# A change to a kernel

A Trainium2 kernel in Tile. Each change is traced through the code before it is run; then its result is given, and at the end why.

## The inputs

From the reference program:

~~~python
D_MODEL = 1024
BATCH = 1
SEQ = 512
DEPTH = 2
N_MIXERS = 4
RMS_EPS = 1e-6
LN_EPS = 1e-5
NEG_INF = -1e30
BIG = 1e9
D_FF = -(-8 * D_MODEL // (3 * 256)) * 256
CONV_WIDTH = 31
NSA_HEAD_DIM = 64
NSA_HEADS = D_MODEL // NSA_HEAD_DIM
NSA_KV_GROUPS = 4
NSA_CMP_BLOCK = 32
NSA_CMP_STRIDE = 16
NSA_SLC_BLOCK = 64
NSA_TOP_N = 16
NSA_LOCAL_BLOCKS = 2
NSA_WINDOW = 512
NSA_Q_CHUNK = 32
NSA_PROJ = NSA_HEADS * NSA_HEAD_DIM + 6 * NSA_KV_GROUPS * NSA_HEAD_DIM + 3 * NSA_HEADS
ROPE_THETA = 500000.0
ROPE_DIMS = NSA_HEAD_DIM // 4
S5_GROUP = 16
S5_STATE = 64
S5_N_GROUPS = D_MODEL // S5_GROUP
POOL_WINDOWS = (2, 4, 8, 16)
POOL_GROUP = D_MODEL // len(POOL_WINDOWS)
kernel_name = 'hybrid_conv_nsa_s5_pool_trunk'
~~~

The reference program's inputs, by name, type and shape:

~~~text
x: float32 [1, 512, 1024]
positions: int32 [512]
norm_mix: float32 [2, 1024]
norm_ffn: float32 [2, 1024]
ffn_w_in: float32 [2, 1024, 5632]
ffn_w_out: float32 [2, 2816, 1024]
conv_w_in: float32 [1, 1024, 2048]
conv_b_in: float32 [1, 2048]
conv_w_dw: float32 [1, 31, 1024]
conv_b_dw: float32 [1, 1024]
conv_ln_g: float32 [1, 1024]
conv_ln_b: float32 [1, 1024]
conv_w_out: float32 [1, 1024, 1024]
nsa_w_in: float32 [1, 1024, 2608]
nsa_q_gain: float32 [1, 64]
nsa_k_gain: float32 [1, 3, 64]
nsa_cmp_pos: float32 [1, 2, 32, 64]
nsa_cmp_w1: float32 [1, 2, 2048, 64]
nsa_cmp_b1: float32 [1, 2, 64]
nsa_cmp_w2: float32 [1, 2, 64, 64]
nsa_w_out: float32 [1, 1024, 1024]
s5_lam_re: float32 [0, 64, 64]
s5_lam_im: float32 [0, 64, 64]
s5_log_step: float32 [0, 64]
s5_b_re: float32 [0, 64, 64, 16]
s5_b_im: float32 [0, 64, 64, 16]
s5_c_re: float32 [0, 64, 16, 64]
s5_c_im: float32 [0, 64, 16, 64]
s5_d: float32 [0, 1024]
s5_w_glu: float32 [0, 1024, 2048]
s5_b_glu: float32 [0, 2048]
pool_w: float32 [0, 4, 256, 256]
pool_scale: float32 [0, 1024]
~~~

## The kernel

This version passes the check below. Parts that the changes do not touch are left out, as marked.

~~~python
import math
from contextlib import ExitStack
import numpy as np
import concourse.bass as bass
import concourse.tile as tile
from concourse import mybir
from concourse._compat import with_exitstack
F32 = mybir.dt.float32
F32R = mybir.dt.float32r
BF16 = mybir.dt.bfloat16
I32 = mybir.dt.int32
AF = mybir.ActivationFunctionType
ALU = mybir.AluOpType
AX = mybir.AxisListType
PSUM = bass.MemoryType.PSUM
P = 128
T = 512
D = 1024
NK = 8
# ... lines 20 to 22 left out
TAPS = 31
# ... lines 24 to 29 left out
V_BA, V_BG, V_BDW, V_LNG, V_LNB = 32, 40, 48, 56, 64
# ... lines 31 to 34 left out
C_CADD = 128
C_CMUL = C_CADD + 256
NCST = C_CMUL + 128
N_MASK = 0
N_VM = 128
N_SEL = N_VM + 256
N_ST = N_SEL + 64
N_E = N_ST + 12
NNSA = N_E + 768
DVE_CONV = (0, 2, 3)
POOL_CONV = (1,)
# ... lines 46 to 58 stand in the diff
WARM0 = 10
WARMS = {"t": 2, "r": 5}
ROOT_AT = (8, 21)
LOW_LAG = 3
QV_ORDER = (0, 1, 2, 3, 4, 5, 6, 7, 8, 9)
VW = (304, 256)
NSA_HOOKS = ("", "", "a", "b", "", "", "", "lc")
Q_MID = {0: ("oa", "kz"), 1: ("ob",), 2: ("k0", "k1", "cm", "kr"), 4: ("s2", "qz", "m", "v3"), 5: ("qr",),
         6: ("s3", "v4"), 7: ("s4", "v5")}
Q_END = {0: ("ka",), 1: ("kc",), 2: ("k2", "k3", "v2"), 3: ("k4", "k5"), 4: ("qa",), 5: ("o",),
         7: ("p", "p0")}
VHOOKS = (((("s5", "p1"), "z1", (), ("zr", "z2")), (("p4", "p5", "p6"), (), (), ()),
           ((), (), (), ("p2", "p3", "p7"))),
          (((), (), "S0", "S1"), ("S2", "S3", ("S4", "p8"), "S5"), ((), "S6", "S7", ())))
EVAC_V = ((1, 3), (1, 3))
ATT = {
    "PE": "S03 f2:2 f11:2 f10:2 a S00 S02 S13 C:2 b S01 c S10 f01:1 f00:1 O2:2 O1:2 O3:2 O0:2 d S12 S11",
    "DVE": "a b R12:1 R11:1 R03 Ef11:2 R00 r12:1 R02 Ef10:2 c r10:1 R01 R13 r02 R10 L:3 d r00",
    "ACT": "X13:1 Ef2:2 X12:1 a b X10:1 c H:3 X11:1 X03 X00 X02 X01 d Ef01:1 Ef00:1",
# ... lines 78 to 82 left out
FFN_H = ((1, 1), (2, 2))
NREG = 4
NST = NF - NREG
# ... lines 86 to 98 left out
OUT_SUMS = ((2, 3, (2,)), (3, 3, (2, 0)), (5, 3, (2, 0, 1)), (6, 0, (2,)))
# ... lines 100 to 105 left out
def _two_pi_pieces():
    rest, out = 2.0 * math.pi, []
    for _ in range(4):
# ... lines 109 to 116 left out
def trunk(ctx: ExitStack, tc: tile.TileContext, A, out):
    nc = tc.nc
    cst = ctx.enter_context(tc.tile_pool(name="cst", bufs=1))
    xp = ctx.enter_context(tc.tile_pool(name="xp", bufs=1))
    wp = ctx.enter_context(tc.tile_pool(name="wp", bufs=3))
    tp = ctx.enter_context(tc.tile_pool(name="tp", bufs=2))
    hx = [ExitStack()]
    hps = [hx[0].enter_context(tc.tile_pool(name="hp", bufs=1, reuse_waits="tile"))]
    cnt = [0]
    def nm(s):
        cnt[0] += 1
        return f"{s}_{cnt[0]}"
# ... lines 129 to 171 left out
    raws, raw_dma, split, los = {}, {}, {}, set()
    pin = {}
    def after(a, b):
        if b is not None:
            tc.add_manual_dep(a.ins, b.ins.name, mybir.DependencyInfo(
                mybir.DependencyClass.NoSync, mybir.DependencyReason.DATA), reason="order")
        return a
    state = {"next": 0, "end": 18}
    hold = [False]
# ... lines 181 to 184 left out
    def w_dma(i, eng=None):
        if i in raws or i >= len(units):
            return
        ap, cols = units[i]
        t = wp.tile([P, 1024], F32, tag="wr", name=f"wr{i}")
        raw_dma[i] = parted(after((eng or nc.sync).dma_start(t[:, :cols], ap), state.get("behind")))
        raws[i] = t
    def w_hi(i):
        if i in split or i >= len(units):
            return
        w_dma(i)
        cols = units[i][1]
        hi = wp.tile([P, 1024], F32R, tag="wh", name=f"wh{i}", bufs=2)
        lo = wp.tile([P, 1024], F32R, tag="wl", name=f"wl{i}", bufs=2)
        state["wh"] = parted(after(nc.scalar.activation(hi[:, :cols], raws[i][:, :cols], AF.Copy), pin.get(AF)))
        split[i] = (hi, lo)
    def w_lo(i=None):
        i = state["next"] if i is None else i
        if i in los or i not in split:
            return
        cols = units[i][1]
        hi, lo = split[i]
        parted(after(nc.vector.tensor_tensor(lo[:, :cols], raws[i][:, :cols], hi[:, :cols], ALU.subtract), pin.get(ALU)))
        los.add(i)
# ... lines 209 to 231 left out
    cb = cx0.enter_context(tc.tile_pool(name="cb", bufs=1, side="right"))
    ph = cb.tile([P, NPH], F32, name="ph")
# ... lines 234 to 239 left out
    def v(col, n=1):
        return vec[:, col:col + n]
    ones1 = cst.tile([P, 1], F32, name="ones1")
    nc.gpsimd.memset(ones1, 1.0 / D)
    onesb = cst.tile([P, P], F32, name="onesb")
# ... lines 245 to 248 left out
        held(nc.tensor.matmul(ps, wh, xh, start=first, stop=False))
        held(nc.tensor.matmul(ps, wh, xl, start=False, stop=False))
        held(nc.tensor.matmul(ps, wl, xh, start=False, stop=last))
# ... lines 252 to 256 left out
        for _ in range(3):
# ... lines 258 to 267 left out
    def warm(ps, n, behind=None):
        for _ in range(n):
            after(nc.tensor.matmul(ps.rearrange("p (a b) -> p a b", a=4), zb,
                                   zb[:, None, :].to_broadcast([P, 4, P]), start=True, stop=True), behind)
    hh, hl = [None] * NK, [None] * NK
    def split_hi(m, gcol):
        hh[m] = hps[0].tile([P, T], F32R, tag=f"hh{m}", name=nm(f"hh{m}"))
        parted(nc.scalar.activation(hh[m], x[m], AF.Copy, scale=v(gcol + m)))
    def split_lo(m, gcol):
        hl[m] = hps[0].tile([P, T], F32R, tag=f"hl{m}", name=nm(f"hl{m}"))
# ... lines 278 to 292 left out
        ps = pool.tile([P, T], F32, tag=tag, name=nm("ssq"))
# ... lines 294 to 300 left out
    def norm_b(r, pool, tag):
        ps2 = pool.tile([P, T], F32, tag=tag, name=nm("rbc"))
        for t in range(4):
            held(nc.tensor.matmul(ps2[:, t * P:(t + 1) * P], r[:, t:t + 1].to_broadcast([P, P]), ident,
                                  start=True, stop=True))
        R = tp.tile([P, T], F32, tag="Rb", name=nm("Rb"), bufs=1)
        nc.scalar.activation(R, ps2, AF.Copy)
        return R
    def proj_start(pool, tag, xh, xl, hooks=None, pre=None, low_last=False):
        hooks = hooks or {}
        pss = [pool.tile([P, T], F32, tag=tag, name=nm("pp")) for _ in range(4)]
        if pre:
            pre(0)
        for i in range(4):
            wh, wl = next_w()
            for k2 in range(2):
                k = 2 * i + k2
                if pre and k + 1 < NK:
                    pre(k + 1)
                for m in range(4):
                    c = slice(k2 * T + m * P, k2 * T + (m + 1) * P)
                    if low_last:
                        first, last = k == 0, k == NK - 1
                        kept = tc.keep_in_program_order
                        kept(nc.tensor.matmul(pss[m], wh[:, c], xh[k], start=first, stop=False))
                        kept(nc.tensor.matmul(pss[m], wl[:, c], xh[k], start=False, stop=False))
                        if m < 3:
                            continue
                        for n in range(4):
                            c = slice(k2 * T + n * P, k2 * T + (n + 1) * P)
                            kept(nc.tensor.matmul(pss[n], wh[:, c], xl[k], start=False, stop=last))
                        continue
                    mm3(pss[m], wh[:, c], wl[:, c], xh[k], xl[k], k == 0, k == NK - 1)
                    if (k, m) in hooks:
                        hooks[k, m]()
                if k2 == 0:
                    w_lo()
# ... lines 338 to 362 stand in the diff
                kept = tc.keep_in_program_order
                kept(nc.tensor.matmul(ps, wh[:, c], xh[k], start=k == 0, stop=False))
                kept(nc.tensor.matmul(ps, wh[:, c], xl[k], start=False, stop=False))
                kept(nc.tensor.matmul(ps, wl[:, c], xh[k], start=False, stop=k == NK - 1))
            else:
                mm3(ps, wh[:, c], wl[:, c], xh[k], xl[k], k == 0, k == NK - 1)
            if k == 3:
                w_lo()
                if mid:
                    mid()
        return ps
    angles = [tc.dram_tile([P, T], F32, name=nm("angle")) for _ in range(2)]
    def rope_tables(new, follow):
        pos = new(I32)
        pf, n, sinT, cosT = (new(F32) for _ in range(4))
# ... lines 378 to 381 left out
        yield lambda: follow(nc.gpsimd.dma_start(pos, A["positions"].partition_broadcast(P)))
        yield g("tensor_copy", pf, pos)
        yield g("tensor_scalar", pf, pf, v(V_INVF), None, ALU.mult)
        yield g("tensor_scalar", n, pf, 1.0 / (2.0 * math.pi), big, ALU.mult, ALU.add)
        yield g("tensor_scalar", n, n, -big, None, ALU.add)
        for c in _two_pi_pieces():
            yield g("scalar_tensor_tensor", pf, n, -c, pf, ALU.mult, ALU.add)
        yield g("tensor_scalar", pf, pf, lim, -lim, ALU.min, ALU.max)
        yield lambda: (follow(nc.scalar.activation(sinT, pf, AF.Sin)), follow(nc.scalar.activation(n, pf, AF.Abs)),
                       follow(nc.scalar.activation(cosT, n, AF.Sin, bias=halfpi, scale=-1.0)))
        yield g("tensor_scalar", sinT, sinT, v(V_SGN), None, ALU.mult)
        yield lambda: (nc.gpsimd.dma_start(angles[0], cosT), nc.gpsimd.dma_start(angles[1], sinT))
    def conv_module():
        with ExitStack() as cx:
            cp = cx.enter_context(tc.tile_pool(name="cp", bufs=1, side="right"))
            ct = cx.enter_context(tc.tile_pool(name="ct", bufs=2, side="right"))
            pa = cx.enter_context(tc.tile_pool(name="pa", bufs=1, space=PSUM))
            px = ExitStack()
            pm = px.enter_context(tc.tile_pool(name="pm", bufs=4, space=PSUM))
            pc = px.enter_context(tc.tile_pool(name="pc", bufs=2, space=PSUM))
            warm(pc.tile([P, T], F32, tag="pc", name="warm"), WARM0)
            u = [cp.tile([P, 32 + T], F32, tag=f"u{i}", name=f"u{i}") for i in range(NK)]
            for i in range(NK):
                nc.gpsimd.memset(u[i][:, :32], 0.0)
            vch = [t[:, 32:] for t in u]
            vt = [None] * NK
            band = {}
            def load_band(j):
                t = cp.tile([P, 320, 16], F32, tag="bd", bufs=BAND_BUFS, name=f"bd{j}")
                for h in range(2):
                    tc.keep_in_program_order(nc.gpsimd.dma_start(t[:, 160 * h:160 * h + 160], A["bands"][j, :, 160 * h:160 * h + 160]))
                band[j] = t
            pend = [pm.tile([P, T], F32, tag="pm", name=nm("pp")) for _ in range(2)]
            pe = tc.keep_in_program_order
            hold[0] = True
            def square(k):
                pe(nc.scalar.activation(vch[k], x[k], AF.Square))
            def gather(a, b):
                pe(nc.vector.tensor_tensor(vch[a], vch[a], vch[b], ALU.add))
            for i in range(NK // 2):
                a, b = 2 * i, 2 * i + 1
                split_hi(a, V_NM0)
                if i == 3:
                    split_hi(b, V_NM0)
                    w_hi(i)
                else:
                    w_hi(i)
                    split_hi(b, V_NM0)
                split_lo(a, V_NM0)
                if i == 3:
                    split_lo(b, V_NM0)
                    w_lo(i)
                else:
                    w_lo(i)
                    split_lo(b, V_NM0)
                state["next"] += 1
                for k in range(i, i + 4):
                    w_dma(k)
                if i == 2:
                    load_tables()
                wh, wl = split[i]
                for w, z, k in (((wh, hh, a), (wh, hl, a), (wl, hh, a), (wh, hh, b), (wl, hh, b), (wh, hl, b)) if i < 3
                                else ((wh, hh, a), (wh, hh, b), (wh, hl, a), (wh, hl, b), (wl, hh, a), (wl, hh, b))):
                    for m in range(2):
                        c = slice(k % 2 * 256 + m * P, k % 2 * 256 + (m + 1) * P)
                        pe(nc.tensor.matmul(pend[m], w[:, c], z[k], start=k == 0 and w is wh and z is hh,
                                            stop=k == NK - 1 and z is (hh if w is wl else None) and i == 3))
            for k in range(6):
                square(k)
            w_hi(4)
            square(6)
            square(7)
            w_hi(5)
# ... lines 455 to 458 left out
            gather(0, 4)
            w_lo(4)
            gather(0, 6)
            gather(0, 7)
            w_lo(5)
            hold[0] = False
            acc = vch[0]
            held = ct.tile([P, 1], F32, name="held", bufs=1)
            tc.keep_in_program_order(nc.gpsimd.tensor_copy(held, hl[NK - 1][:, :1]))
            for n in range(BAND_BUFS):
                load_band(n)
# ... lines 470 to 535 stand in the diff
                        taps.pop(0)()
            def views():
                z = tc.dram_tile([8, P, 64], F32, name=nm("swap"))
                return z.rearrange("r p t -> p r t"), z.rearrange("r (c g) t -> (r c) g t", g=8)
            def conv_pe_load(i):
# ... lines 541 to 585 stand in the diff
            def ln_shift(i):
# ... lines 587 to 615 stand in the diff
                ce, q, n = sh["g", PE_CONV[j]]
                for g0 in range(0, 8, n):
# ... lines 618 to 626 stand in the diff
                ps = pm.tile([P, 4, 2, 2, 32], F32, tag="pm", name="lnrt")
                for b in range(4):
                    w = nc.tensor.transpose(ps[:, b].rearrange("p a b c -> p (a b c)"),
                                            rows[:, 2 * b:2 * b + 2].rearrange("p a t -> p (a t)"), ident)
                last["pe"] = w
                st = sh["st"] = ct.tile([P, 2, 4], F32, name="st4", bufs=1)
                nc.vector.tensor_reduce(st, ps[:, :, :, :, 0].rearrange("p t h e -> p e t h"), AX.X, ALU.add)
            def ln_rows():
                red = ct.tile([P, 64], F32, name="red", bufs=1)
                nc.vector.tensor_reduce(red, sh["G"].rearrange("p g t -> p t g"), AX.X, ALU.add)
                ps = pa.tile([P, 8], F32, tag="pst", name="lnpt", bufs=1)
                for o in range(2):
                    w = nc.tensor.matmul(ps[64 * o:64 * o + 64], red, ph[:, 32 + 8 * o:40 + 8 * o], start=True, stop=True)
                st = sh["st"]
                nc.vector.tensor_tensor(st, st, ps.rearrange("p (e b) -> p e b", e=2), ALU.add)
                mean, msq = st[:, 0], st[:, 1]
                def spread(z, tag):
                    pb = pa.tile([P, T], F32, tag=tag, name=nm("lnb"), bufs=1)
                    for b in range(4):
                        w = nc.tensor.matmul(by_phase(pb)[:, 2 * b:2 * b + 2], z[:, b:b + 1].to_broadcast([P, P]),
# ... lines 647 to 649 left out
                warm(sh["w"], WARMS["t"], w)
                var = ct.tile([P, 4], F32, name="var4", bufs=1)
                nc.vector.scalar_tensor_tensor(var, mean, -1.0, mean, ALU.mult, ALU.mult)
                nc.vector.tensor_tensor(var, var, msq, ALU.add)
                nc.vector.tensor_scalar(var, var, 0.0, LN_EPS, ALU.max, ALU.add)
                t = ct.tile([P, 4], F32, name="sd4", bufs=1)
                rs = ct.tile([P, 4], F32, name="rs4", bufs=1)
                nc.scalar.activation(t, var, AF.Sqrt)
                nc.vector.reciprocal(rs, t)
                nc.vector.scalar_tensor_tensor(t, rs, -0.5, rs, ALU.mult, ALU.mult)
                nc.vector.tensor_tensor(t, t, var, ALU.mult)
                sh["end"] = nc.vector.scalar_tensor_tensor(rs, t, 1.5, rs, ALU.add, ALU.mult)
                rb, w = spread(rs, "pa")
# ... lines 663 to 728 stand in the diff
            w_lo(18)
            rs, mr = ln_rows()
            px.close()
            po = cx.enter_context(tc.tile_pool(name="po", bufs=6, space=PSUM, reuse_waits="tile"))
            ah, al = [], []
            chain = {sh["end"].ins.engine: sh["end"]}
            def kept(z):
                chain[z.ins.engine] = after(z, chain.get(z.ins.engine))
                return z
            def ln_low(i):
                h_, l_, y = box[i]
                kept(nc.vector.tensor_tensor(l_, y, h_, ALU.subtract))
            def ln_out(i):
                if i in PE_CONV:
                    vch[i] = cp.tile([P, T], F32, tag="c", bufs=4, name=f"c{i}")
                    kept(nc.vector.tensor_tensor(by_phase(vch[i]), vt[i], by_phase(mr), ALU.subtract))
                else:
                    kept(nc.vector.tensor_tensor(vch[i], vch[i], mr, ALU.subtract))
                pin[ALU] = kept(nc.vector.tensor_tensor(vch[i], vch[i], rs, ALU.mult))
                y = ct.tile([P, T], F32, tag="A", bufs=3, name=f"lny{i}")
                if i == 0:
                    box["a"] = [cp.tile([P, NK, T], F32R, tag="bd", bufs=BAND_BUFS, name=f"a{s}") for s in range(2)]
                h_, l_ = (z[:, i, :] for z in box["a"])
                for z in (h_, y):
                    pin[AF] = kept(nc.scalar.activation(z, vch[i], AF.Silu, scale=v(V_LNG + i), bias=v(V_LNB + i)))
                box[i] = h_, l_, y
                ah.append(h_)
                al.append(l_)
                if i:
                    ln_low(i - 1)
                if i == NK - 1:
                    ln_low(i)
            box = {}
            pss = proj_start(po, "po", ah, al, pre=ln_out, low_last=True)
            state["behind"] = None
            pin.clear()
            acc = new_acc()
            follow = dict(chain) | {last["pool"].ins.engine: last["pool"]}
            def table(dt):
                return cp.tile([P, 8, 68], dt, tag="uf", bufs=len(PE_CONV), name=nm("tab")).rearrange(
                    "p a b -> p (a b)")[:, :T]
            tables = list(rope_tables(table, lambda z: after(z, follow[z.ins.engine])))
            for m in range(NK):
                ps = pss[m] if m < 4 else proj_tile(po, "po", ah, al)
                nc.vector.tensor_tensor(x[m], x[m], ps, ALU.add)
                finish_x(m, V_NF0, acc, nc.vector)
                for _ in range(3 if m > 2 else 0):
                    if tables:
                        tables.pop(0)()
            assert not tables
        return acc
    def ffn(acc, gnext, layer):
        gcol = (V_NF0, V_NF1)[layer]
        H = T // 2
        pe = tc.keep_in_program_order
        with ExitStack() as cx:
            fp = cx.enter_context(tc.tile_pool(name="fp", bufs=1, side="right", reuse_waits="tile"))
            ft = cx.enter_context(tc.tile_pool(name="ft", bufs=1, side="right", reuse_waits="tile"))
            pm = cx.enter_context(tc.tile_pool(name="fpm", bufs=6, space=PSUM, reuse_waits="tile"))
            pa = cx.enter_context(tc.tile_pool(name="fpa", bufs=2, space=PSUM, reuse_waits="tile"))
            so = cx.enter_context(tc.tile_pool(name="so", bufs=1, side="right", reuse_waits="tile"))
# ... lines 790 to 793 left out
            def norm_1():
                with tc.high_priority(offset=200):
                    box["r"] = norm_a(acc, pa, "pa")
                pin[ALU] = state["root"]
            def norm_2():
                box["R"] = norm_b(box["r"], pa, "pa")
            hold[0] = "pe"
            pss = proj_start(pm, "pm", hh, hl, {FFN_H[0]: norm_1, FFN_H[1]: norm_2})
            hold[0] = False
            pin.clear()
            R = box["R"]
# ... lines 805 to 818 left out
                    ys[f] = hps[0].tile([P, T], F32, tag=f"h{'hl'[k // NK]}{k % NK}", name=nm("y"))
# ... lines 820 to 856 left out
            S, S2, raw, part = {}, {}, {}, {}
# ... lines 858 to 864 left out
            def s_base(k, u, eng=None):
                p, q_, _ = OUT_SUMS[k]
                n = "S6" if p == 6 else "S"
                if k == 0 and u < 3:
                    sums[n, u] = so.tile([P, 2 * T], F32, tag="S", bufs=3, name=nm("So"))[:, :UC]
# ... lines 870 to 872 left out
            def s_more(k, u):
                p, _, qs = OUT_SUMS[k]
                pe(nc.gpsimd.dma_start(sums["S6" if p == 6 else "S", u], quarter(layer, qs[-1], u)[0], accum_op=ALU.add))
            def s_pre(n):
                if n < NST:
                    S[n] = so.tile([P, 2 * T], F32, tag="S", bufs=3, name=nm("S"))
# ... lines 879 to 906 left out
            def block(ps, w, k, o, wide, first, last):
                wh, wl = w
# ... lines 909 to 924 left out
            def bank():
                return pm.tile([P, T], F32, tag="pm", name=nm("st"))
# ... lines 927 to 942 left out
            def pair(n, prev):
                q = dict(n=n, a=bank())
                last = n == NST - 1
# ... lines 946 to 992 left out
                    mids.append(proj_tile(pm, "pm", fixed=True))
# ... lines 994 to 1006 left out
            hps[0] = hx[0].enter_context(tc.tile_pool(name="hp", bufs=1, reuse_waits="tile"))
# ... lines 1008 to 1013 left out
            pss, w = {}, next_w(False)
            def plain(w, blocks, k0=0):
                wh, wl = w
                for k, (m, f) in enumerate(blocks, k0):
                    if m not in pss:
                        pss[m] = bank() if m < 3 else pa.tile([P, T], F32, tag="pa", name=nm("st"))
# ... lines 1020 to 1033 left out
            def half(h, i, t):
# ... lines 1035 to 1069 left out
                hi = wp.tile([P, 1024], F32R, tag="wh", name=nm("soh"), bufs=2)
                lo = wp.tile([P, 1024], F32R, tag="wl", name=nm("sol"), bufs=2)
                pe(nc.scalar.activation(hi[:, :n], z, AF.Copy))
                return (hi, lo), lambda: pe(nc.vector.tensor_tensor(lo[:, :n], z, hi[:, :n], ALU.subtract))
            AD, B = {}, {}
# ... lines 1075 to 1101 left out
            todo = {}
            def at(key, *fs):
                todo.setdefault(key, []).extend(fs)
# ... lines 1105 to 1190 left out
    def nsa(acc, gnext):
# ... lines 1192 to 1199 left out
        def pool(cxx, name, bufs, **kw):
            return cxx.enter_context(tc.tile_pool(name=name, bufs=bufs, **kw))
# ... lines 1202 to 1232 left out
        def rs_a(ps, spread=True):
# ... lines 1234 to 1246 left out
            pt = p2.tile([P, 4, n], F32, tag="p2", name=nm("qat"))
# ... lines 1248 to 1265 left out
            py = p2.tile([P, T], F32, tag="p2", name=nm("qyt"))
# ... lines 1267 to 1277 left out
        p2 = pool(p2x, "ap2", 3, space=PSUM, reuse_waits="tile")
# ... lines 1279 to 1289 left out
        kr = [qk.tile([P, 16, 2, 32], F32, tag="S", name=f"kr{c}", bufs=3) for c in range(2)]
# ... lines 1291 to 1299 left out
        box = {}
        def norm_1():
            box["r"] = norm_a(acc, p2, "p2", epsa)
        def norm_2():
            box["R"] = norm_b(box["r"], p2, "p2")
# ... lines 1305 to 1311 left out
        pss = proj_start(px, "px", hh, hl, nsa_hooks())
        rt, R = box["r"], box["R"]
        def to_cmp(c, a):
            return kr[c][:, :, a, :].rearrange("p q n -> p n q")
        def cmp_move(c):
            kb[c] = qk.tile([P, 8, 2, 66], F32, tag="S", name=f"kb{c}", bufs=3)
            for par in range(2):
                nc.gpsimd.dma_start(kb[c][:, :, par, 64:], A["cpos"][:, c])
                for o in range(2):
                    src = kr[c][par * 64:par * 64 + 64].rearrange("p (q o) a n -> p q o (a n)", o=2)[:, :, o, :]
# ... lines 1322 to 1408 left out
            z = p2.tile([P, 65], F32, tag="p2", name=nm("z"))
# ... lines 1410 to 1435 left out
                pks = [p2.tile([P, DH], F32, tag="p2", name=nm("pk")) for _ in range(1 + c)]
# ... lines 1437 to 1465 left out
        fixed = [False]
        def kept(z):
            return tc.keep_in_program_order(z) if fixed[0] else z
        def q_pair(p):
# ... lines 1470 to 1484 left out
            def low(jj):
                z = own["l", jj] = qk.tile([P, T], F32R, tag="q2", name=nm("ql"), bufs=Q2B)
                kept(nc.vector.tensor_tensor(z, oT[2 * p + jj], own["h", jj], ALU.subtract))
                S = qk.tile([P, 1088], F32R, tag="S", name=nm("St"), bufs=3)
# ... lines 1489 to 1527 left out
            def sums():
# ... lines 1529 to 1532 left out
                r0 = 2 * (p % 2)
# ... lines 1534 to 1544 left out
            def part_hi():
                ph = q3[1].tile([P, T], F32R, tag="pch", name=nm("pch"))
                kept(nc.scalar.activation(ph, box["pct"], AF.Copy))
                pcT[p] = (ph,)
            def part_lo():
                ph, = pcT[p]
# ... lines 1551 to 1605 left out
        gates = ap_.tile([P, 4, 48], F32, name="gates")
        def v_mm(hf, wn, pst, k0, n, w, hooks):
            wh, wl = wn
            both = w > 256
            for t in range(4):
                for k in range(k0, k0 + n):
# ... lines 1612 to 1614 left out
                    sp = k == NK - 1 and (both or t % 2 == 1)
# ... lines 1616 to 1621 left out
                ends = hf == 0 and k0 + n == NK
# ... lines 1623 to 1668 left out
        def run(*zs):
            for z in zs:
                if isinstance(z, tuple):
                    run(*z)
                elif z in extra:
                    extra[z]()
# ... lines 1675 to 1681 left out
        def sigm():
            g2 = gates.rearrange("p a b -> p (a b)")
# ... lines 1684 to 1704 left out
        pv = pool(pvx, "apv", 1, space=PSUM, **rw)
# ... lines 1706 to 1709 left out
        def begin(j, par, br):
            n = 2 * j + br - 1
            U = dict(j=j, par=par, br=br)
# ... lines 1713 to 1715 left out
        def rows(U, t):
            if t == 0:
                return U["P0"]
            if "P" not in U:
                U["P"] = q3[(2 * U["j"] + U["br"] - 1) % 2].tile([P, 1280 - P], F32, tag="Pm", name=nm("Pm"), bufs=2)
            return U["P"][:, offs(t):offs(t) + P * (t + 1)]
        n_s = [0]
        def score_mm(U, t, V=None):
# ... lines 1724 to 1727 left out
            ps = pS[len(pS) > 1 and n_s[0] % 3 == 0].tile([P, T], F32, tag="S", name=nm("S"))
# ... lines 1729 to 1737 left out
        def score_max(U, t, V=None):
            for u in (U, V) if t == 0 else (U,):
                kept(nc.vector.tensor_tensor_reduce(rows(u, t), u.pop(("ps", t)), mask[:, T - P * (t + 1):],
                                                    rq[u["j"] // 4][:, t, 2 * (u["j"] % 4) + u["par"]:][:, :1],
                                                    3e38, ALU.add, ALU.min, u["mx"][:, t:t + 1]))
        def score_exp(U, t, V=None):
# ... lines 1744 to 1769 left out
            pt = box[f] = p2.tile([P, T], F32, tag="p2", name=nm("T"))
# ... lines 1771 to 1787 left out
        def compressed(j):
            o = ob[j] = (p2, pO)[j % 2].tile([P, T], F32, tag="O", name=nm("O"), bufs=1)
            o_left[j] = 8
            ph, pl = pcT[j // 2]
# ... lines 1792 to 1813 left out
        U = {}
# ... lines 1815 to 1821 left out
        def core(work):
# ... lines 1823 to 1830 left out
            for w in range(1, last_w + 1):
                for e, q in ATT.items():
                    for z in q.split():
                        z, _, lag = z.partition(":")
# ... lines 1835 to 1915 left out
        pvs = [pv.tile([P, T], F32, name=nm("pv")) for _ in range(2)]
# ... lines 1917 to 1923 left out
        fixed[0] = hold[0] = True
# ... lines 1925 to 1932 left out
        fixed[0] = hold[0] = False
# ... lines 1934 to 1978 left out
    ph = np.zeros((P, NPH), np.float32)
# ... lines 1980 to 2013 left out
        o["ph"][:, PH_B + 8 * n:PH_B + 8 * n + 8] = np.tile(bdw[i], (8, 1))
# ... lines 2015 to 2020 left out
        for ph in range(8):
# ... lines 2022 to 2047 left out
        gate, up = t[r::2], t[r + 1::2]
# ... lines 2049 to 2090 left out
~~~

## The check

Each version is built for the chip and then run in the instruction-level simulator with its race detector on. The run must end, and the outputs must be finite and agree with the reference within bounds. A version can fail by a data race, a semaphore race, a deadlock, NaN or inf, wrong values, a read of memory that it has not written, or a refusal by the build. The simulator fills memory that was never written with NaN and refuses most reads of bytes that still belong to an earlier tile. Tile gives a tile its slot at its first write; tiles of one tag take their slots in the order in which the code first writes them, while other ready work may be reordered; a deadlock over slots is found when the kernel is built.

## Change 1, to the kernel above

~~~diff
--- before.py
+++ after.py
@@ -46,13 +46,19 @@
 PE_CONV = (4, 5, 6, 7)
 SHARED = {2: 9, 3: 13}
 SHIFTED = (3,)
-TAPS_AT = {2: (4, 3), 3: (4, 3), 4: (4, 3), 5: (4, 3), 6: (4, 3), 7: (4, 3)}
 LN_ORDER = (0, 1, 2, 3)
 BAND_BUFS = 3
 SPLIT = {7: 2}
 EH = 2
-CONV_AT = {4: ("s", "d3"), 6: ("n0",), 7: ("n1", "c4"),
-           8: ("w", "c5", "c6", "p", "m0", "m1", "g0", "g1", "n2", "n3", "c7", "m2", "m3", "t", "g2", "g3")}
+TILES = {
+    3: "W D1 w D3",
+    4: "G W H w S U A4 D3", 5: "W A3 D2 w D4",
+    6: "G W H w S U A4 D3", 7: "W A3 D2 w D4",
+    8: "G W H w S U p2 p3 A4 D3", 9: "W A3 D2 w D4",
+    10: "G W H w S U A4 D3", 11: "W s A3 D2 w b D4",
+    12: "G W H w S U A4 D3", 13: "W A3 D2 w D4 c4",
+    14: "G W H w S U A4 e4 D3 l3", 15: "W n0 A3 D2 w D4"}
+TAIL = ("W G H S U w c5 A4 D3 e5 c6 n1 D6 A4 D1 e6 B j2 n2 m0 m1 g0 g1 c7 A4 D8 j3 n3 e7 B m2 m3 t g2 g3")
 NLN = len(LN_ORDER)
 PH_B = 48
 NPH = PH_B + 8 * len(PE_CONV)
@@ -338,25 +344,10 @@
                 if k in hooks:
                     hooks[k]()
         return pss
-    def proj_tile(pool, tag, xh=None, xl=None, mid=None, fixed=False, each=None):
+    def proj_tile(pool, tag, xh=None, xl=None, mid=None, fixed=False):
         xh, xl = xh or hh, xl or hl
         ps = pool.tile([P, T], F32, tag=tag, name=nm("pp"))
         wh, wl = next_w()
-        if fixed == "lag":
-            todo = []
-            for k in range(NK + LOW_LAG):
-                if k >= LOW_LAG:
-                    todo.append((wl, xh, k - LOW_LAG))
-                if k < NK:
-                    todo += [(wh, xh, k), (wh, xl, k)]
-            for n, (w, z, k) in enumerate(todo):
-                tc.keep_in_program_order(nc.tensor.matmul(ps, w[:, k * P:(k + 1) * P], z[k], start=n == 0,
-                                                          stop=n == len(todo) - 1))
-                if n == len(todo) // 2:
-                    w_lo()
-                if each:
-                    each(n + 1)
-            return ps
         for k in range(NK):
             c = slice(k * P, (k + 1) * P)
             if fixed:
@@ -470,66 +461,98 @@
             R = None
             last = {}
             def norm_1():
-                hold[0] = True
                 last["r"] = norm_a(acc, pa, "pa")
-                hold[0] = False
             def norm_2():
                 nonlocal R
-                hold[0] = True
                 R = norm_b(last["r"], pa, "pa")
-                hold[0] = False
-            def glu(i, pA, pG):
-                gr = ct.tile([P, T], F32, tag="A", bufs=3, name=f"gr{i}")
-                y = nc.vector.tensor_tensor(gr, pG, R, ALU.mult)
-                last["glu_act"] = nc.scalar.activation(gr, gr, AF.Sigmoid, bias=v(V_BG + i))
-                ar = pA
-                after(nc.vector.tensor_tensor(ar, pA, R, ALU.mult), y)
+            pss = {}
+            gates = {}
+            def tile(n, each=None):
+                ps = pss[n] = pm.tile([P, T], F32, tag="pm", name=nm("pp"))
+                wh, wl = split[n + 2]
+                todo = []
+                for k in range(NK + LOW_LAG):
+                    if k >= LOW_LAG:
+                        todo.append((wl, hh, k - LOW_LAG))
+                    if k < NK:
+                        todo += [(wh, hh, k), (wh, hl, k)]
+                for m, (w, z, k) in enumerate(todo):
+                    pe(nc.tensor.matmul(ps, w[:, k * P:(k + 1) * P], z[k], start=m == 0, stop=m == len(todo) - 1))
+                    if each:
+                        each(m + 1)
+            def gate(i):
+                gates[i] = ct.tile([P, T], F32, tag="A", bufs=3, name=f"gr{i}")
+                pe(nc.vector.tensor_tensor(gates[i], pss[2 * i + 1], R, ALU.mult))
+            def sigmoid(i):
+                pe(nc.scalar.activation(gates[i], gates[i], AF.Sigmoid, bias=v(V_BG + i)))
+            def linear(i):
+                pe(nc.vector.tensor_tensor(pss[2 * i], pss[2 * i], R, ALU.mult))
+            def gated(i):
+                ar, gr = pss[2 * i], gates[i]
                 if i in PE_CONV:
                     dst = u[i][:, 32:].rearrange("p (r t) -> p t r", r=8)
                     ar, gr = (z.rearrange("p (t r) -> p t r", r=8) for z in (ar, gr))
                 else:
                     dst = u[i][:, 32:]
-                last["glu"] = nc.vector.scalar_tensor_tensor(dst, ar, v(V_BA + i), gr, ALU.add, ALU.mult)
+                pe(nc.vector.scalar_tensor_tensor(dst, ar, v(V_BA + i), gr, ALU.add, ALU.mult))
+                if i in PE_CONV:
+                    ups[i] = conv_pe_load(i)
+                elif i in POOL_CONV:
+                    conv_pool(i)
             def wtap(i, j):
                 return wdw[:, i * TAPS + j:i * TAPS + j + 1]
             def conv_dve(i):
-                c = pc.tile([P, T], F32, tag="pc", name=f"cv{i}")
+                n = TAPS - SHARED.get(i, 0)
+                c = [pc.tile([P, T], F32, tag="pc", name=f"cv{i}{e}") for e in range(2)]
+                src = lambda j: u[i][:, 2 + j:2 + j + T]
                 if i in SHIFTED:
                     b = ct.tile([P, T], F32, tag="ptap", name=nm("bs"), bufs=1)
-                    nc.scalar.activation(b, sh["s"], AF.Identity, scale=-1.0, bias=v(V_BDW + i))
-                    z = nc.vector.scalar_tensor_tensor(c, u[i][:, 2:2 + T], wtap(i, 0), b, ALU.mult, ALU.add)
+                    pe(nc.scalar.activation(b, sh["s"], AF.Identity, scale=-1.0, bias=v(V_BDW + i)))
+                    pe(nc.vector.scalar_tensor_tensor(c[0], src(0), wtap(i, 0), b, ALU.mult, ALU.add))
                 else:
-                    z = nc.vector.tensor_scalar(c, u[i][:, 2:2 + T], wtap(i, 0), v(V_BDW + i), ALU.mult, ALU.add)
-                after(z, last.get("dve"))
-                n = TAPS - SHARED.get(i, 0)
-                for j in range(1, n):
-                    dst = vch[i] if j == TAPS - 1 else c
-                    last["dve"] = nc.vector.scalar_tensor_tensor(dst, u[i][:, 2 + j:2 + j + T], wtap(i, j), c,
-                                                                 ALU.mult, ALU.add)
-                if i in SHARED:
-                    parts[i] = c
+                    pe(nc.vector.tensor_scalar(c[0], src(0), wtap(i, 0), v(V_BDW + i), ALU.mult, ALU.add))
+                yield
+                pe(nc.vector.tensor_scalar(c[1], src(1), wtap(i, 1), None, ALU.mult))
+                yield
+                half = ct.tile([P, T], F32, tag="half", name=f"half{i}", bufs=1)
+                end = (n - 2) // 2 * 2 + 1
+                for j in range(2, n):
+                    dst = half if j == end else vch[i] if j == TAPS - 1 else c[j % 2]
+                    pe(nc.vector.scalar_tensor_tensor(dst, src(j), wtap(i, j), c[j % 2], ALU.mult, ALU.add))
+                    yield
+                    if j == (n - 2 if n == TAPS else n - 1):
+                        pe(nc.vector.tensor_tensor(c[0], c[0], half, ALU.add))
+                        yield
+                parts[i] = c[0]
                 vt[i] = vch[i]
+            def conv_dve_all():
+                for i in DVE_CONV:
+                    yield from conv_dve(i)
+            dve_taps = conv_dve_all()
             taps, parts = [], {}
             def conv_pool(i, j0=0):
-                c = cp.tile([P, T], F32, tag="pacc", bufs=2, name=nm("pv"))
+                box = {}
                 whole = i in POOL_CONV
                 def one(j):
+                    if j == j0:
+                        box["c"] = cp.tile([P, T], F32, tag="pacc", bufs=2, name=nm("pv"))
+                    c = box["c"]
                     z = c if j == j0 else ct.tile([P, T], F32, tag="tap", bufs=4, name=nm("tap"))
                     src, w = u[i][:, 2 + j:2 + j + T], wtap(i, j)
                     if j == j0 and whole:
-                        y = nc.scalar.activation(z, src, AF.Identity, scale=w, bias=v(V_BDW + i))
+                        pe(nc.scalar.activation(z, src, AF.Identity, scale=w, bias=v(V_BDW + i)))
                     else:
-                        y = nc.scalar.activation(z, src, AF.Copy, scale=w)
-                    for z_ in (last.get("tap"), last.get("glu_act"), state["wh"]):
-                        after(y, z_)
-                    last["tap"] = y
+                        pe(nc.scalar.activation(z, src, AF.Copy, scale=w))
                     if j > j0:
                         dst = vch[i] if whole and j == TAPS - 1 else c
-                        last["pool"] = after(nc.gpsimd.tensor_tensor(dst, c, z, ALU.add), last.get("pool"))
+                        last["pool"] = pe(nc.gpsimd.tensor_tensor(dst, c, z, ALU.add))
                     if j == TAPS - 1 and not whole:
-                        after(nc.vector.tensor_tensor(vch[i], parts[i], c, ALU.add), last.get("uf"))
+                        ends[i] = c
                 taps.extend(lambda j=j: one(j) for j in range(j0, TAPS))
                 vt[i] = vch[i]
+            ends = {}
+            def join(i):
+                pe(nc.vector.tensor_tensor(vch[i], parts[i], ends[i], ALU.add))
             def some_taps(n):
                 for _ in range(n):
                     if taps:
@@ -541,45 +564,46 @@
                 f = cp.tile([P, 8, 68], F32, tag="uf", bufs=len(PE_CONV), name=f"uf{i}")
                 nc.gpsimd.memset(f[:, :, :4], 0.0)
                 chan, phase = views()
-                nc.sync.dma_start(chan, u[i][:, 32:].rearrange("p (r t) -> p r t", r=8))
-                last["load"] = nc.sync.dma_start(f[:, :, 4:], phase)
+                pe(nc.sync.dma_start(chan, u[i][:, 32:].rearrange("p (r t) -> p r t", r=8)))
+                last["load"] = pe(nc.sync.dma_start(f[:, :, 4:], phase))
                 return f
             backs = []
             def send_backs():
                 while backs:
-                    last["back"] = after(nc.sync.dma_start(*backs.pop(0)), last["load"])
+                    last["back"] = pe(nc.sync.dma_start(*backs.pop(0)))
+            def bias(j):
+                nb[j] = cp.tile([P, 8, 64], F32, tag="c", bufs=4, name=f"nb{j}")
+                pe(nc.gpsimd.tensor_tensor(
+                    nb[j], ph[:, PH_B + 8 * j:PH_B + 8 * j + 8].unsqueeze(2).to_broadcast([P, 8, 64]),
+                    sh["sp"][:, None, :].to_broadcast([P, 8, 64]), ALU.subtract))
+            nb, cps = {}, {}
             def conv_pe(j, i, f):
-                ce = f[:, :, 4:]
-                chan, phase = views()
-                nb = cp.tile([P, 8, 64], F32, tag="c", bufs=4, name=f"nb{i}")
-                nc.gpsimd.tensor_tensor(
-                    nb, ph[:, PH_B + 8 * j:PH_B + 8 * j + 8].unsqueeze(2).to_broadcast([P, 8, 64]),
-                    sh["sp"][:, None, :].to_broadcast([P, 8, 64]), ALU.subtract)
                 n = SPLIT.get(i, 8)
                 for g0 in range(0, 8, n):
-                    ps = pm.tile([P, n, 64], F32, tag="pm", name=f"cpe{i}")
+                    ps = cps[i, g0] = pm.tile([P, n, 64], F32, tag="pm", name=f"cpe{i}")
                     for g in range(n):
                         for s in range(5):
                             for e in range(EH):
                                 m = 8 // EH
                                 b = (5 * (g0 + g) + s) * 8 + m * e
                                 w = band[j][:, b:b + m, :].rearrange("p a b -> p (a b)")
-                                last["conv"] = nc.tensor.matmul(
+                                pe(nc.tensor.matmul(
                                     ps[e * 64:e * 64 + 16 * m, g, :], w, f[:, g0 + g, 4 - s:68 - s],
-                                    start=s == 0, stop=s == 4)
+                                    start=s == 0, stop=s == 4))
+            def conv_out(j, i, f):
+                ce = f[:, :, 4:]
+                chan, phase = views()
+                n = SPLIT.get(i, 8)
+                for g0 in range(0, 8, n):
                     gs = slice(g0, g0 + n)
-                    z = last["uf"] = nc.vector.tensor_tensor(ce[:, gs], ps, nb[:, gs], ALU.add)
-                    nc.sync.dma_start(phase[:, gs], ce[:, gs])
-                    y = nc.scalar.activation(nb[:, gs], ce[:, gs], AF.Square)
+                    z = pe(nc.vector.tensor_tensor(ce[:, gs], cps[i, g0], nb[j][:, gs], ALU.add))
+                    pe(nc.sync.dma_start(phase[:, gs], ce[:, gs]))
+                    y = pe(nc.scalar.activation(nb[j][:, gs], ce[:, gs], AF.Square))
                     if j == len(PE_CONV) - 1 and g0 == 0:
                         last["evac"] = {ALU: z, AF: y}
-                if j + BAND_BUFS < len(PE_CONV):
-                    load_band(j + BAND_BUFS)
                 vt[i] = u[i][:, 32:].rearrange("p (r t) -> p r t", r=8)
                 backs.append((vt[i], chan))
-                if len(ups) == len(PE_CONV):
-                    send_backs()
-                sh["g", i] = ce, nb, n
+                sh["g", i] = ce, nb[j], n
             sh = {}
             def by_phase(z):
                 return z.rearrange("p (t r) -> p r t", r=8)
@@ -587,29 +611,27 @@
                 ps = pa.tile([P, T], F32, tag="pa", name="shift")
                 few = ct.tile([P, P], F32, name="few", bufs=1)
                 nc.gpsimd.memset(few, 1.0 / P)
-                nc.tensor.matmul(ps, few, vt[i], start=True, stop=True)
+                pe(nc.tensor.matmul(ps, few, vt[i], start=True, stop=True))
                 s = ps
                 s2 = cp.tile([P, 8, 64], F32, tag="c", bufs=4, name="s2")[:16]
-                nc.scalar.activation(s2, by_phase(ps[:16]), AF.Copy)
+                pe(nc.scalar.activation(s2, by_phase(ps[:16]), AF.Copy))
                 z = tc.dram_tile([8, 16, 64], F32, name=nm("swap"))
-                nc.sync.dma_start(z.rearrange("r c t -> c r t"), s2)
+                pe(nc.sync.dma_start(z.rearrange("r c t -> c r t"), s2))
                 sp = cp.tile([P, 64], F32, name="sp")
-                nc.sync.dma_start(sp, z.rearrange("r c t -> (r c) t"))
+                pe(nc.sync.dma_start(sp, z.rearrange("r c t -> (r c) t")))
                 sh["s"], sh["sp"] = s, sp
             def ln_stat(i):
                 if i not in SHIFTED:
-                    after(nc.vector.tensor_tensor(vch[i], vt[i], sh["s"], ALU.subtract), last["glu"])
+                    pe(nc.vector.tensor_tensor(vch[i], vt[i], sh["s"], ALU.subtract))
                 q = ct.tile([P, T], F32, tag="A", name=f"lsq{i}", bufs=3)
-                z = nc.scalar.activation(q, vch[i], AF.Square)
-                after(z, last["glu_act"])
+                pe(nc.scalar.activation(q, vch[i], AF.Square))
                 return q
             def ln_sum(n, q):
                 if n == 0:
                     sh["ps"] = pa.tile([P, T], F32, tag="pst", name="lnst", bufs=1)
                 for e, z in enumerate((vch[LN_ORDER[n]], q)):
                     r0 = 64 * (n % 2) + 32 * e
-                    z = nc.tensor.matmul(sh["ps"][r0:r0 + 32], onesb[:, :32], z, start=n < 2, stop=n >= NLN - 2)
-                    last["pe"] = after(z, last["conv"])
+                    last["pe"] = pe(nc.tensor.matmul(sh["ps"][r0:r0 + 32], onesb[:, :32], z, start=n < 2, stop=n >= NLN - 2))
             def ph_sum(j):
                 if j == 0:
                     sh["G"] = pm.tile([P, 8, 64], F32, tag="pm", name="lng")
@@ -618,9 +640,8 @@
                     gs = slice(g0, g0 + n)
                     for e, z in enumerate((ce, q)):
                         r0 = 64 * (j % 2) + 32 * e
-                        z = nc.tensor.matmul(sh["G"][r0:r0 + 32, gs], ph[:, :32], z[:, gs], start=j < 2,
-                                             stop=j >= len(PE_CONV) - 2 and g0 + n == 8)
-                        last["pe"] = after(z, last["conv"])
+                        last["pe"] = pe(nc.tensor.matmul(sh["G"][r0:r0 + 32, gs], ph[:, :32], z[:, gs], start=j < 2,
+                                                         stop=j >= len(PE_CONV) - 2 and g0 + n == 8))
             def ln_tok():
                 rows = ct.tile([P, 8, 64], F32, tag="ptap", name="rows", bufs=1)
                 nc.scalar.activation(rows, by_phase(sh["ps"]), AF.Copy)
@@ -663,66 +684,76 @@
                 warm(sh["w"], WARMS["r"], w)
                 return rb, mb
             ups = {}
-            def after_glu(i):
-                if i in PE_CONV:
-                    ups[i] = conv_pe_load(i)
-                else:
-                    if i in POOL_CONV:
-                        conv_pool(i)
-                        return
-                    if i not in SHIFTED:
-                        conv_on_v(i)
-            def conv_on_v(i):
-                with tc.high_priority(offset=-100000):
-                    conv_dve(i)
-                if i in SHARED:
-                    conv_pool(i, TAPS - SHARED[i])
-            def at(i):
-                for z in CONV_AT.get(i, ()):
-                    if z == "s":
+            def run(tokens, n):
+                for t in tokens.split():
+                    z, k = t[0], int(t[1:] or -1)
+                    i = n // 2 - 1
+                    if z == "W":
+                        w_hi(n + 3)
+                    elif z == "w":
+                        w_lo(n + 3)
+                        if n < 15:
+                            w_dma(n + 6)
+                    elif z == "G":
+                        gate(i)
+                    elif z == "S":
+                        sigmoid(i)
+                    elif z == "H":
+                        linear(i)
+                    elif z == "U":
+                        gated(i)
+                    elif z == "A":
+                        some_taps(k)
+                    elif z == "D":
+                        for _ in range(k):
+                            if next(dve_taps, 0) == 0:
+                                break
+                    elif z == "s":
                         ln_shift(LN_ORDER[0])
+                    elif z == "b":
+                        for j in range(len(PE_CONV)):
+                            bias(j)
+                    elif z == "j":
+                        join(k)
                     elif z == "p":
-                        some_taps(len(taps))
-                    elif z[0] == "d":
-                        conv_on_v(int(z[1:]))
+                        conv_pool(k, TAPS - SHARED[k])
+                    elif z == "r":
+                        for m in range(18, 21):
+                            w_dma(m)
+                    elif z == "c":
+                        conv_pe(PE_CONV.index(k), k, ups[k])
+                    elif z == "l":
+                        load_band(k)
+                    elif z == "e":
+                        conv_out(PE_CONV.index(k), k, ups[k])
+                    elif z == "B":
+                        send_backs()
+                    elif z == "n":
+                        sh["n", k] = ln_stat(LN_ORDER[k])
+                    elif z == "m":
+                        ln_sum(k, sh["n", k])
+                    elif z == "g":
+                        ph_sum(k)
                     elif z == "t":
                         ln_tok()
-                    elif z == "w":
-                        sh["w"] = pc.tile([P, T], F32, tag="pc", name="warm")
-                    elif z[0] == "n":
-                        sh[z] = ln_stat(LN_ORDER[int(z[1:])])
-                    elif z[0] == "m":
-                        ln_sum(int(z[1:]), sh["n" + z[1:]])
-                    elif z[0] == "g":
-                        ph_sum(int(z[1:]))
                     else:
-                        c = int(z[1:])
-                        conv_pe(PE_CONV.index(c), c, ups[c])
-            for i in range(1, NK):
-                def gated():
-                    glu(i - 1, *pend)
-                    after_glu(i - 1)
-                def norms(n):
-                    if n == ROOT_AT[0]:
-                        norm_1()
-                    if n == ROOT_AT[1]:
-                        norm_2()
-                        gated()
-                pA = proj_tile(pm, "pm", each=norms if i == 1 else None, fixed="lag" if i == 1 else False)
-                if i > 1:
-                    gated()
-                some_taps(TAPS_AT.get(i, (0, 0))[0])
-                pG = proj_tile(pm, "pm", fixed="lag" if i == 1 else False)
-                some_taps(TAPS_AT.get(i, (0, 0))[1])
-                pend = (pA, pG)
-                at(i)
-            glu(NK - 1, *pend)
-            after_glu(NK - 1)
+                        raise ValueError(t)
+            def norms(n):
+                if n == ROOT_AT[0]:
+                    norm_1()
+                if n == ROOT_AT[1]:
+                    norm_2()
+                    run("G S H U", 2)
+            pss.update(enumerate(pend))
+            hold[0] = True
+            for n in range(2, 2 * NK):
+                tile(n, norms if n == 2 else None)
+                run(TILES.get(n, ""), n)
+            state["next"] = 18
             state["end"] = len(units)
-            for k in range(18, 21):
-                w_dma(k)
-                after(raw_dma[k], last["load"])
-            at(8)
+            run(TAIL, 2 * NK)
+            hold[0] = False
+            sh["w"] = pc.tile([P, T], F32, tag="pc", name="warm")
             state["behind"] = last["back"]
             pin.update(last["evac"])
             w_hi(18)
~~~

### Trace

1. Hunks, in the diff's order.
 - Constants: `TAPS_AT` and `CONV_AT` go; `TILES` and `TAIL` give token schedules per projection tile.
 - `proj_tile`: loses its "lag" branch and `each`.
 - GLU and conv: `tile`, `gate`, `sigmoid`, `linear`, `gated` use `pm` PSUM and ct tag "A". `conv_dve` becomes a generator with two "pc" tiles plus a new ct tile `half`. `conv_pool` allocates "pacc" lazily, and `join` merges the parts.
 - PE conv: split into `bias` (tag "c"), `conv_pe` (tag "pm") and `conv_out`; DMAs are now kept in order.
 - LN statistics: `after` edges become `pe(...)`.
 - Driver: `run` interprets tokens, with `hold[0] = True` throughout; `sh["w"]` (tag "pc") is allocated after `TAIL`.

2. Weights. `tile(n)` reads `split[n + 2]`: tile 2 uses 4 and tile 3 uses 5, both made by `w_hi(4)` and `w_hi(5)`. Token W of n=3 makes 6 (tile 4's), and W of n=14 makes 17 (tile 15's). W of n=15 makes 18, which takes a "wh" slot after tile 14's matmuls on 16 have been emitted. `w_dma(n + 6)` follows `w_lo(n + 3)`, the last reader of one of the three "wr" tiles. Whether 7 and 8 are loaded earlier lies in left-out lines; `w_hi` calls `w_dma(i)` itself in any case. No key is missing.

3. "pm", 4 slots. pss0 to pss3 fill them. Tile 4 needs pss0 or pss1, both read by "G S H U" at the 21st matmul of tile 2. At n=13 the live tiles are 12, 13 and cps4, so tile 14 takes the fourth slot. `run(14)` then frees 12, 13 and, through e4, cps4.
 In `TAIL`, c7 makes 8/2 = 4 tiles while `sh["G"]` is live, which is five on four slots. Does that lock? The fourth tile waits for the evacuation of `cps[7, 0]` in e7 on VectorE. Ahead of it there stand D8 and j3, neither of which reads c7's output. PE therefore waits for VectorE and not the reverse, so this drains.

4. ct "A", 3 slots. Each gr is dead after its U. q0 is written at n=15, gr7 at the start of `TAIL`, then q1 and q2. With gr7 dead, q0, q1 and q2 fill the three. n3 comes after m0 in the code, so q3 takes q0's slot.

5. Taps. `conv_pool(1)` adds 31, p2 adds 9, p3 adds 13, total 53. A counts: n=4 to 15 give 4+3 six times = 42; `TAIL` gives 12 more, 54. Channel 2 ends at tap 40 (n=15), before j2, and channel 3 at 53, before j3. `ends[2]` and `ends[3]` exist when read.

6. `dve_taps` trips.
 - Channel 0: n = 31, yields 1 + 1 + 29 + 1 = 32. `end` = 29, so j=29 writes `half` from c[1], then `c[0] + half`, and j=30 writes `vch[0]`. The arithmetic is right.
 - Channel 2: n = 31 - 9 = 22, yields 2 + 20 + 1 = 23, cumulative 55; `end` = 21, result left in c[0].
 - Channel 3: n = 18, yields 19, cumulative 74.
 Cumulative D calls: n=3: 4; 4: 7; 5: 13; 6: 16; 7: 22; 8: 25; 9: 31; 10: 34; 11: 40; 12: 43; 13: 49; 14: 52; 15: 58; `TAIL` before j2: 61, 67, 68; D8: 76.
 `vt[0]` is set by call 33, and token s at n=11 comes after 34, so `ln_shift` finds a tensor. `parts[2]` is set by call 56 and `parts[3]` by call 75, ahead of j3.

7. "pc", bufs=2, unchanged by the diff. `c = [pc.tile([P, T], F32, tag="pc", ...) for e in range(2)]` takes two banks per channel. Channel 0's tiles are both dead when channel 2 starts at call 33. Can channel 3's pair be placed?
 Channel 2's c[1] dies with its j=21 op. Its c[0] becomes `parts[2]`, whose last reader is `pe(nc.vector.tensor_tensor(vch[i], parts[i], ends[i], ALU.add))`, run by token j2 in `TAIL`.
 Call 56 (n=15) writes channel 3's c[0], which takes the slot channel 2's c[1] left. Call 57 (also n=15) is `pe(nc.vector.tensor_scalar(c[1], src(1), ...))`, the first write of a further "pc" tile. Both slots are held then: one by channel 2's c[0], one by channel 3's c[0], whose own chain runs on past call 57.
 The slot could come only from j2. j2 is a VectorE instruction kept in program order behind call 57, also a kept VectorE instruction. Calls 57 to 68 all precede j2.

8. Does any line let j2 go first? Both go through `pe = tc.keep_in_program_order`, on the same engine, so the order is fixed. Could a third bank exist? pa has tags "pa" and "pst" (2), pm 4, pc 2, which is 8; the Trainium skill's PSUM page gives 8 banks of 2 KiB per partition, and a [128, 512] fp32 tile fills one. The removed code used a single "pc" tile per channel, so `parts[2]` and channel 3's accumulator fitted together; the second accumulator breaks that. The cycle is closed: call 57 waits for the slot, the slot for j2, j2 for call 57.

9. Remaining places. "bd": l3 needs band 0, read by c4 at n=13, ahead of l3 at n=14. "c": `s2` plus the four `nb` share four slots; `s2`'s one reader, the DMA in `ln_shift`, precedes token b. "pacc": channel 3 reuses channel 1's slot after its last add. `bias` runs on GpSimd over SBUF operands only. `half` adds 2 KiB per partition, and a total cannot be formed from the printed lines.

10. Weighing. Most hand-counted schedules close, including the tight c7 tiles. The "pc" cycle does not depend on timing: it holds on every schedule, and slot deadlocks are found at build, before any value is computed. The forecast is a deadlock over the two "pc" slots at channel 3's second accumulator.

Verdict before the run: it deadlocks (chance of passing: 4 in 100).

### Result

The version deadlocked.

~~~text
DeadlockException: Deadlock detected!
Tile cv31_1100 (needed by I-1104, InstTensorScalarPtr from kernel.py::515) is waiting for a slot of tag 'pc' of pool 'pc' (bufs=2); all of that tag's slots are held by cv20_742, cv30_1099.
If the tiles on a line above must be live at the same time, raise bufs= for their tag or give some of them another tag.
  line 2117, in kernel: with tile.TileContext(nc, schedule_with_timeline_sim=True) as tc:
~~~

## Trying a fix

Step 7 found this fault: cv31_1100, needed by I-1104, is call 57's tile; cv20_742 and cv30_1099 hold pc's two slots. With PSUM full, the repair must put channel 2's merged sum outside "pc". The SBUF tile `half` already exists at that point.

~~~diff
--- before.py
+++ after.py
@@ -522,7 +522,7 @@
                     yield
                     if j == (n - 2 if n == TAPS else n - 1):
-                        pe(nc.vector.tensor_tensor(c[0], c[0], half, ALU.add))
+                        pe(nc.vector.tensor_tensor(c[0] if n == TAPS else half, c[0], half, ALU.add))
                         yield
-                parts[i] = c[0]
+                parts[i] = half
                 vt[i] = vch[i]
             def conv_dve_all():
~~~

Channel 2's merge becomes the last use of cv20, so call 57 finds a free bank. The new risk is `half` with one buffer: channel 3 first writes it at j=17, call 73, while j2 reads channel 2's sum after call 68, so the order closes. Channel 0 still merges into c[0] for tap 30. No space is added. A fault hidden in the tail or a left-out line is the remaining risk. Chance of passing: 83 in 100.

The patched version passed the check.

The build, the simulator and its race detector accept the patched version, which was not run on a chip. The patch cures the fault: channel 2's sum leaves PSUM, and both accumulators stay for every channel. With one buffer, channel 3's first write of `half` must wait for `j2`, an order that the kept VectorE sequence already sets. The try's "must" was too strong: by the slot count, a `j2` placed between calls 56 and 57 would also release `cv20_742` in time. That was not run. The two edits were run only together.

## Why change 1 failed

A tile takes its slot at its first write, as the check states, and keeps it until its last use, as the two holders in the message bear out. A write that needs a slot therefore cannot stand, on one engine's kept order, ahead of the only reader that would release it. Before the change one slot per channel was enough, so a sum waiting for its join left the other slot for the next channel.

On a chip. The build stops while the instructions are being ordered, so no program exists and nothing reaches a chip.

The trace in hindsight. Steps 7 and 8 decided it, and their reading holds. The counts come to 32, 55 and 74 yields. By the tokens there are 68 D calls before `j2` and 76 at the end, but call 75 finds the generator ended and breaks the loop, so step 6's 76th call is never made. The taps need 53 and get 54. The passing run also settles, for the patched version, what the failing build could not: the fourth c7 tile on `pm` of step 3 does not lock, and the loads of units 7 and 8 in step 2 arrive.

To carry over. When an accumulator is split in two under a tag whose `bufs` is unchanged, count the slots at the next channel's first writes, including a partial result kept for a later join. Then check whether that join is held, by program order or through a chain of dependencies, behind the write that needs its slot.
